# Reworking how the streamed adaLN modulation sums are reduced and transposed, and re-spacing the modulation steps across the layer-0 FFN chunks

A Trainium2 kernel in Tile, reviewed for correctness before it was run.

## The reference

~~~python
import jax, jax.numpy as jnp
from jax import lax
import numpy as np
D_MODEL = 1024
BATCH = 1
SEQ = 512
DEPTH = 2
GRID_W = 64
CTX_LEN = 256
N_HEADS = 16
HEAD_DIM = D_MODEL // N_HEADS
NA_ROWS = 8
NA_COLS = 16
CONV_WIDTH = 3
FFN_HIDDEN = -(-8 * D_MODEL // (3 * 256)) * 256
EPS = 1e-6
NEG_INF = -1e30
kernel_name = "hybrid_conv_natten_prefix_dit"
def _rms_norm(x, g):
    xf = x.astype(jnp.float32)
    y = xf * lax.rsqrt(jnp.mean(xf * xf, axis=-1, keepdims=True) + EPS)
    return (y * g.astype(jnp.float32)).astype(x.dtype)
def _modulate(h, shift, scale):
    return h * (1 + scale) + shift
def _swiglu(h, w_in, w_out):
    gate, up = jnp.split(h @ w_in, 2, axis=-1)
    return (jax.nn.silu(gate) * up) @ w_out
def _short_conv_mixer(h, w_in, conv_w, w_out):
    b_gate, c_gate, u = jnp.split(h @ w_in, 3, axis=-1)
    z = c_gate * u
    n = z.shape[1]
    pad = CONV_WIDTH // 2
    zp = jnp.pad(z, ((0, 0), (pad, pad), (0, 0)))
    zc = sum(conv_w[j] * zp[:, j:j + n] for j in range(CONV_WIDTH))
    return (b_gate * zc) @ w_out
def _qkv_heads(h, w_qkv, g_q, g_k):
    q, k, v = jnp.split(h @ w_qkv, 3, axis=-1)
    shp = h.shape[:-1] + (N_HEADS, HEAD_DIM)
    return _rms_norm(q.reshape(shp), g_q), _rms_norm(k.reshape(shp), g_k), v.reshape(shp)
def _neighbourhood_attention(h, hc, w_qkv, g_q, g_k, rpb, w_out, with_ctx_out):
    bsz, n, _ = h.shape
    rows = n // GRID_W
    kh = min(NA_ROWS, rows)
    scale = HEAD_DIM ** -0.5
    q, k, v = _qkv_heads(h, w_qkv, g_q, g_k)
    qc, kc, vc = _qkv_heads(hc, w_qkv, g_q, g_k)
    q_g = q.reshape(bsz, rows, GRID_W, N_HEADS, HEAD_DIM)
    k_g = k.reshape(bsz, rows, GRID_W, N_HEADS, HEAD_DIM)
    v_g = v.reshape(bsz, rows, GRID_W, N_HEADS, HEAD_DIM)
    col = jnp.arange(GRID_W)
    col_start = jnp.clip(col - NA_COLS // 2, 0, GRID_W - NA_COLS)
    col_ok = (col[None, :] >= col_start[:, None]) & (col[None, :] < col_start[:, None] + NA_COLS)
    dc = jnp.clip(col[None, :] - col[:, None] + NA_COLS - 1, 0, 2 * NA_COLS - 2)
    def row_block(r):
        r_start = jnp.clip(r - kh // 2, 0, rows - kh)
        q_r = lax.dynamic_index_in_dim(q_g, r, axis=1, keepdims=False)
        k_r = lax.dynamic_slice_in_dim(k_g, r_start, kh, axis=1)
        v_r = lax.dynamic_slice_in_dim(v_g, r_start, kh, axis=1)
        dr = r_start + jnp.arange(kh) - r + NA_ROWS - 1
        bias = rpb[:, dr][:, :, dc].astype(jnp.float32)
        bias = jnp.where(col_ok[None, None], bias, NEG_INF).transpose(0, 2, 1, 3)
        s_win = jnp.einsum('bqhd,brkhd->bhqrk', q_r, k_r,
                           preferred_element_type=jnp.float32) * scale + bias[None]
        s_ctx = jnp.einsum('bqhd,bchd->bhqc', q_r, kc,
                           preferred_element_type=jnp.float32) * scale
        s = jnp.concatenate([s_win.reshape(bsz, N_HEADS, GRID_W, kh * GRID_W), s_ctx], axis=-1)
        p = jax.nn.softmax(s, axis=-1).astype(v.dtype)
        p_win = p[..., :kh * GRID_W].reshape(bsz, N_HEADS, GRID_W, kh, GRID_W)
        p_ctx = p[..., kh * GRID_W:]
        return (jnp.einsum('bhqrk,brkhd->bqhd', p_win, v_r)
                + jnp.einsum('bhqc,bchd->bqhd', p_ctx, vc))
    o = lax.map(row_block, jnp.arange(rows))
    o = jnp.moveaxis(o, 0, 1).reshape(bsz, n, D_MODEL)
    y = o @ w_out
    if not with_ctx_out:
        return y, None
    sc = jnp.einsum('bqhd,bkhd->bhqk', qc, kc, preferred_element_type=jnp.float32) * scale
    pc = jax.nn.softmax(sc, axis=-1).astype(vc.dtype)
    oc = jnp.einsum('bhqk,bkhd->bqhd', pc, vc).reshape(bsz, hc.shape[1], D_MODEL)
    return y, oc @ w_out
def setup_inputs(seed: int = 0) -> dict:
    key = jax.random.key(seed)
    ks = jax.random.split(key, 18)
    D = D_MODEL
    n_conv = (DEPTH + 1) // 2
    n_attn = DEPTH // 2
    def nrm(k, shape):
        return jax.random.normal(k, shape, jnp.float32)
    def lin(k, shape, fan_in, gain=1.0):
        return nrm(k, shape) * (gain * fan_in ** -0.5)
    def norm_gain(k, shape):
        return 1.0 + 0.05 * nrm(k, shape)
    return {
        "x": nrm(ks[0], (BATCH, SEQ, D)),
        "c": nrm(ks[1], (BATCH, D)),
        "ctx": nrm(ks[2], (BATCH, CTX_LEN, D)),
        "c_ctx": nrm(ks[3], (D,)),
        "w_ada": lin(ks[4], (DEPTH, D, 6 * D), D, 0.5),
        "b_ada": 0.02 * nrm(ks[5], (DEPTH, 6 * D)),
        "norm_mix": norm_gain(ks[6], (DEPTH, D)),
        "norm_ffn": norm_gain(ks[7], (DEPTH, D)),
        "conv_w_in": lin(ks[8], (n_conv, D, 3 * D), D),
        "conv_w": lin(ks[9], (n_conv, CONV_WIDTH, D), CONV_WIDTH),
        "conv_w_out": lin(ks[10], (n_conv, D, D), D),
        "attn_w_qkv": lin(ks[11], (n_attn, D, 3 * D), D),
        "attn_q_norm": norm_gain(ks[12], (n_attn, HEAD_DIM)),
        "attn_k_norm": norm_gain(ks[13], (n_attn, HEAD_DIM)),
        "attn_rpb": 0.02 * nrm(ks[14], (n_attn, N_HEADS, 2 * NA_ROWS - 1, 2 * NA_COLS - 1)),
        "attn_w_out": lin(ks[15], (n_attn, D, D), D),
        "ffn_w_in": lin(ks[16], (DEPTH, D, 2 * FFN_HIDDEN), D),
        "ffn_w_out": lin(ks[17], (DEPTH, FFN_HIDDEN, D), FFN_HIDDEN),
    }
def reference(x, c, ctx, c_ctx, w_ada, b_ada, norm_mix, norm_ffn,
              conv_w_in, conv_w, conv_w_out,
              attn_w_qkv, attn_q_norm, attn_k_norm, attn_rpb, attn_w_out,
              ffn_w_in, ffn_w_out):
    for i in range(DEPTH):
        update_ctx = i < DEPTH - 1
        j = i // 2
        mod = jax.nn.silu(c) @ w_ada[i] + b_ada[i]
        mod_c = jax.nn.silu(c_ctx) @ w_ada[i] + b_ada[i]
        sh1, sc1, g1, sh2, sc2, g2 = jnp.split(mod[:, None, :], 6, axis=-1)
        sh1c, sc1c, g1c, sh2c, sc2c, g2c = jnp.split(mod_c, 6, axis=-1)
        h = _modulate(_rms_norm(x, norm_mix[i]), sh1, sc1)
        hc = _modulate(_rms_norm(ctx, norm_mix[i]), sh1c, sc1c)
        if i % 2 == 0:
            y = _short_conv_mixer(h, conv_w_in[j], conv_w[j], conv_w_out[j])
            yc = _short_conv_mixer(hc, conv_w_in[j], conv_w[j], conv_w_out[j]) if update_ctx else None
        else:
            y, yc = _neighbourhood_attention(h, hc, attn_w_qkv[j], attn_q_norm[j], attn_k_norm[j],
                                             attn_rpb[j], attn_w_out[j], update_ctx)
        x = x + g1 * y
        x = x + g2 * _swiglu(_modulate(_rms_norm(x, norm_ffn[i]), sh2, sc2), ffn_w_in[i], ffn_w_out[i])
        if update_ctx:
            ctx = ctx + g1c * yc
            ctx = ctx + g2c * _swiglu(_modulate(_rms_norm(ctx, norm_ffn[i]), sh2c, sc2c),
                                      ffn_w_in[i], ffn_w_out[i])
    return x
_drawn_inputs = setup_inputs
def setup_inputs(seed=0):
    import zlib
    import numpy as np
    out = dict(_drawn_inputs(seed))
    spreads = {}
    factors = {'ctx': 2.89, 'norm_ffn': 2.809, 'attn_q_norm': 8.0, 'attn_k_norm': 8.0, 'attn_rpb': 200.0}
    for name, (base, spread) in spreads.items():
        noise = np.random.default_rng([zlib.crc32(name.encode()), seed]).standard_normal(out[name].shape)
        drawn = base * np.exp(spread * noise) if base else spread * noise
        out[name] = __import__('jax').numpy.asarray(drawn.astype(out[name].dtype))
    for name, factor in factors.items():
        out[name] = (out[name] * factor).astype(out[name].dtype)
    return out
~~~

## The kernel before

This version passed the check below.

Parts that the change does not touch are left out, as marked.

~~~python
from contextlib import ExitStack, nullcontext
import numpy as np
import concourse.bass as bass
import concourse.tile as tile
from concourse import mybir
from concourse._compat import with_exitstack
F32 = mybir.dt.float32
F32R = mybir.dt.float32r
AF = mybir.ActivationFunctionType
ALU = mybir.AluOpType
AX = mybir.AxisListType
P = 128
D = 1024
KT = D // P
NX = 512
NC = 256
NH = 16
HD = 64
HID = 2816
HT = HID // P
EPS = 1e-6
BIG = 1e30
V_BADA, V_NMIX, V_NFFN, V_CONV, V_C, V_CC, V_QN, V_KN = 0, 96, 112, 128, 152, 160, 168, 169
V_N = 170
C_ID, C_IND, C_MASK = 0, 128, 160
MASK_AT = {0: (0, 192), 1: (192, 256), 2: (192, 256), 3: (448, 192)}
C_SEL = C_MASK + 640
C_N = C_SEL + 128
# ... lines 29 to 45 left out
):
    nc = tc.nc
    const = ctx.enter_context(tc.tile_pool(name="const", bufs=1))
    xr = ctx.enter_context(tc.tile_pool(name="xr", bufs=1))
    hx = ctx.enter_context(tc.tile_pool(name="hx", bufs=1))
    wp = ctx.enter_context(tc.tile_pool(name="wp", bufs=3))
    nrm = ctx.enter_context(tc.tile_pool(name="nrm", bufs=2))
    psum = ctx.enter_context(tc.tile_pool(name="psum", bufs=1, space=bass.MemoryType.PSUM))
    rings, turn = {}, {}
    def deal(**uses):
        rings.clear()
        rings.update(uses)
    def bank(use, name):
        ring = rings[use]
        turn[use] = turn.get(use, -1) + 1
        return psum.tile([P, 512], F32, name=name, tag=f"b{ring[turn[use] % len(ring)]}")
    vt = const.tile([P, V_N], F32, name="vt")
    nc.sync.dma_start(out=vt, in_=vec)
    ct = const.tile([P, C_SEL], F32, name="ct")
    nc.scalar.dma_start(out=ct[:, :C_MASK], in_=cst[:, :C_MASK])
    ident = ct[:, C_ID:C_ID + P]
    ind = ct[:, C_IND:C_IND + 32]
    sel = const.tile([P, P], F32R, name="sel")
    sel_raw = nrm.tile([P, P], F32, name="sel_raw", tag="y", bufs=1)
    nc.scalar.dma_start(out=sel_raw, in_=cst[:, C_SEL:])
    nc.vector.tensor_copy(out=sel, in_=sel_raw)
    ones = const.tile([P, 32], F32, name="ones")
    nc.vector.memset(ones, 1.0)
    ones2 = const.tile([P, 2, 32], F32, name="ones2")
    nc.vector.memset(ones2, 0.0)
    nc.vector.memset(ones2[:, 0, 0:1], 1.0)
    nc.vector.memset(ones2[:, 1, 1:2], 1.0)
    eps = const.tile([P, 1], F32, name="eps")
    nc.vector.memset(eps, EPS)
    pick = const.tile([P, 4], F32, name="pick")
    nc.gpsimd.memset(pick, 0.0)
    for j in range(4):
        nc.gpsimd.memset(pick[32 * j:32 * j + 1, j:j + 1], 1.0)
    mod = [const.tile([P, 2, 48], F32, name=f"mod{i}") for i in range(2)]
    gains = {(0, 0): const.tile([P, 2, KT], F32, name="gain00")}
    x_t = [xr.tile([P, NX], F32, name=f"x{f}") for f in range(KT)]
    cc = [xr.tile([P, NX], F32, name=f"c{f}", tag=f"o{f}") for f in range(KT // 2)]
    c_t = [cc[f % 4][:, f // 4 * NC:(f // 4 + 1) * NC] for f in range(KT)]
    class Group:
        def __init__(self, key, tiles, cond, c0, n):
            self.key, self.cond, self.c0, self.n = key, cond, c0, n
            self.tiles = [t[:, c0:c0 + n] for t in tiles]
        def of(self, operand):
            return [[t[:, self.c0:self.c0 + self.n] for t in part] for part in operand]
    X, C = Group("x", x_t, 0, 0, NX), Group("c", c_t, 1, 0, NC)
    XA, XB = Group("x", x_t, 0, 0, NX // 2), Group("x", x_t, 0, NX // 2, NX // 2)
    FULL = {"x": X, "c": C}
    def in_order(inst):
        return tc.keep_in_program_order(inst)
    def load_set():
        return tc.keep_in_program_order(nc.scalar.add_instruction(mybir.InstLoadActFuncSet(
            name=nc.get_next_instruction_name(), engine=mybir.EngineType.Activation, act_func_set_id=6)))
    def behind(inst, prev):
        tc.add_manual_dep(inst, prev.name, mybir.DependencyInfo(
            mybir.DependencyClass.NoSync, mybir.DependencyReason.DATA), reason="order")
    def split(hi, lo, src, after=None, ordered=False):
        pinned = in_order if ordered else lambda m: m
        a = pinned(nc.scalar.copy(out=hi, in_=src))
        b = pinned(nc.vector.tensor_tensor(out=lo, in0=src, in1=hi.bitcast(F32), op=ALU.subtract))
        for m, prev in zip((a, b), after or ()):
            behind(m.ins, prev)
        return a.ins, b.ins
    hold = {}
    class Stream:
# ... lines 115 to 118 left out
        def _emit(self):
            key, half, src, nk, wide = self.items[len(self.done)]
            if key not in self.blocks:
                raw = wp.tile([P, 2048], F32, name="raw", tag="raw")
# ... lines 123 to 127 left out
            wh = wp.tile([P, 8 * P], F32R, name="wh", tag="wh")
            wl = wp.tile([P, 8 * P], F32R, name="wl", tag="wl")
# ... lines 130 to 143 left out
    def single(key, w, r0, nk, c0):
        return [(key, 0, w[r0:r0 + nk * P, c0:c0 + P].rearrange("(k p) c -> p k c", p=P), nk, P)]
    def mm3_steps(outs, ws, hi, lo, step=0, first=True, last=True):
        nk = len(hi)
        for k in range(nk):
            for i, (part, src) in enumerate(((0, hi), (1, hi), (0, lo)) if len(outs) > 1 else ((0, hi), (0, lo), (1, hi))):
                for ps, w in zip(outs, ws):
                    m = nc.tensor.matmul(ps, w[k][part], src[k], start=(first and k == i == 0),
                                         stop=(last and k == nk - 1 and i == 2))
                    if mm3_steps.pin or mm3_steps.pin_all:
                        in_order(m)
                        mm3_steps.pin = False
                    if k == i == 0:
                        mm3_steps.begun.append(m.ins)
                    mm3_steps.last = m.ins
            if step and k % step == step - 1 and k < nk - 1:
                yield k
    mm3_steps.begun, mm3_steps.pin, mm3_steps.pin_all = [], False, False
    def mm3(outs, ws, hi, lo, hooks=None, first=True, last=True):
        mm3_steps.begun = []
        for k in mm3_steps(outs, ws, hi, lo, 1 if hooks else 0, first, last):
            if hooks and k in hooks:
                hooks[k]()
                mm3_steps.pin = True
    class Ada:
        def __init__(self, pool, cs):
# ... lines 170 to 172 left out
        def first_load(self, k0, n, part):
            nk = 8 // n
            raw = wp.tile([P, 2048], F32, name="raw", tag="raw")
            raw = raw.rearrange("p (k w c) -> p k w c", k=nk, w=2)
            for w in range(2):
                c0 = w * D + k0 * P
                in_order(nc.sync.dma_start(
                    out=raw[:, :, w, :], in_=w_ada[0, part * nk * P:(part + 1) * nk * P, c0:c0 + n * P].rearrange(
                        "(k p) c -> p k c", p=P)))
            return raw
        def first_sum(self, n, part, raw):
# ... lines 184 to 186 left out
            for j in range(4):
                for k in range(part * nk, part * nk + nk):
                    kk = k - part * nk
                    in_order(nc.tensor.matmul(
                        self.ps[32 * j:32 * j + 32, :wd], self.cs[:, k, :], raw[:, kk, j // 2, j % 2 * wd:(j % 2 + 1) * wd],
                        start=(k == 0), stop=(k == KT - 1)))
        def first_finish(self, k0, n):
            wd = n // 2 * P
            row = nrm.tile([P, 512], F32, name="row", tag="row", bufs=1)
            nc.scalar.copy(out=row[:, :wd], in_=self.ps[:, :wd])
            tp = bank("ada", "ada_tp")
            for s in range(n // 2):
                in_order(nc.tensor.transpose(out=tp[:, s * P:(s + 1) * P], in_=row[:, s * P:(s + 1) * P],
                                             identity=ident))
            tv = tp[:, :wd].rearrange("p (s w j m) -> p w j s m", s=n // 2, w=2, j=2)
            def cols(v):
                return v.rearrange("p (w k) -> p w k", w=2)[:, :, k0:k0 + n].rearrange("p w (j s) -> p w j s", j=2)
            for cond in range(2):
                nc.vector.tensor_tensor(out=cols(mod[0][:, cond, 0:16]), in0=tv[:, :, :, :, cond],
                                        in1=cols(vt[:, V_BADA:V_BADA + 16]), op=ALU.add)
                nc.vector.scalar_tensor_tensor(
                    out=gains[(0, 0)][:, cond, k0:k0 + n], in0=mod[0][:, cond, 8 + k0:8 + k0 + n], scalar=1.0,
                    in1=vt[:, V_NMIX + k0:V_NMIX + k0 + n], op0=ALU.add, op1=ALU.mult)
        def also(self):
            self.flush()
            self.step()
        def step(self, n=1):
            for _ in range(n):
                if self.pos < len(self.steps):
                    self._step(*self.steps[self.pos])
                    self.pos += 1
        def _step(self, i, q, half):
            raw = wp.tile([P, 2048], F32, name="raw", tag="raw")
            raw = raw.rearrange("p (k c) -> p k c", k=4)
            nc.sync.dma_start(out=raw, in_=w_ada[i, half * 512:(half + 1) * 512, q * 512:(q + 1) * 512].rearrange(
                "(k p) c -> p k c", p=P))
            both = i == 0 or q < 4
            if half == 0:
                self.flush()
                self.acc = [self.pool.tile([P, 512], F32, name=f"aa{c}", tag=f"aa{c}{q % 2}", bufs=1) for c in range(1 + both)]
            for kk in range(4):
                k = half * 4 + kk
                for c in range(1 + both):
                    w = self.cs[:, k, c:c + 1]
                    acc = self.acc[c]
                    if c == 0:
                        if k == 0:
                            nc.vector.tensor_scalar(out=acc, in0=raw[:, kk, :], scalar1=w, scalar2=None, op0=ALU.mult)
                        else:
                            nc.vector.scalar_tensor_tensor(out=acc, in0=raw[:, kk, :], scalar=w, in1=acc,
                                                           op0=ALU.mult, op1=ALU.add)
                    elif k == 0:
                        nc.scalar.activation(out=acc, in_=raw[:, kk, :], func=AF.Copy, scale=w)
                    else:
                        pr = nrm.tile([P, 512], F32, name="pr", tag="t")
                        nc.scalar.activation(out=pr, in_=raw[:, kk, :], func=AF.Copy, scale=w)
                        nc.gpsimd.tensor_tensor(out=acc, in0=acc, in1=pr, op=ALU.add)
            if half == 0:
                return
            self.todo.append((i, q, both, self.acc))
        def flush(self):
            if len(self.todo) < 2:
                return
            two, self.todo = self.todo, []
            i, q, both, _ = two[0]
            self.ps = bank("ada", "ada_ps")
            for c in range(1 + both):
                for j, (_, _, _, accs) in enumerate(two):
                    in_order(nc.tensor.matmul(self.ps[32 * j:32 * j + 32, :], ones2[:, c, :], accs[c],
                                              start=(c == 0), stop=(c == both)))
            self.finish(i, q // 2)
        def finish(self, i, g):
            row = nrm.tile([P, 512], F32, name="row", tag="row", bufs=1)
            nc.scalar.copy(out=row[0:64, :], in_=self.ps[0:64, :])
            tp = bank("ada", "ada_tp")
            for s in range(4):
                in_order(nc.tensor.transpose(out=tp[:, s * 64:(s + 1) * 64], in_=row[0:64, s * P:(s + 1) * P],
                                             identity=ident[0:64, 0:64]))
            tv = tp[:, 0:256].rearrange("p (s j m) -> p j s m", s=4, j=2)
            ba = vt[:, V_BADA + i * 48 + g * 8:V_BADA + i * 48 + g * 8 + 8].rearrange("p (j s) -> p j s", j=2)
            conds = range(2 if i == 0 or g < 2 else 1)
            for cond in conds:
                nc.vector.tensor_tensor(
                    out=mod[i][:, cond, g * 8:g * 8 + 8].rearrange("p (j s) -> p j s", j=2),
                    in0=tv[:, :, :, cond], in1=ba, op=ALU.add)
            if g not in (1, 4):
                return
            which = 0 if g == 1 else 1
            base = V_NMIX if which == 0 else V_NFFN
            gt = const.tile([P, 2, KT], F32, name=f"gain{i}{which}")
            for cond in conds:
                nc.vector.scalar_tensor_tensor(
                    out=gt[:, cond, :], in0=mod[i][:, cond, g * 8:g * 8 + 8], scalar=1.0,
                    in1=vt[:, base + i * KT:base + (i + 1) * KT], op0=ALU.add, op1=ALU.mult)
            gains[(i, which)] = gt
    def modv(i, cond, which, f):
        return mod[i][:, cond, which * 8 + f:which * 8 + f + 1]
    def newton(v, y):
        nc.vector.tensor_tensor(out=v, in0=v, in1=y, op=ALU.mult)
        nc.vector.scalar_tensor_tensor(out=v, in0=v, scalar=-0.5, in1=y, op0=ALU.mult, op1=ALU.mult)
        return nc.vector.scalar_tensor_tensor(out=y, in0=v, scalar=1.5, in1=y, op0=ALU.add, op1=ALU.mult)
    def rsqrt(v, y):
        nc.scalar.activation(out=y, in_=v, func=AF.Ln)
        nc.scalar.activation(out=y, in_=y, func=AF.Exp, scale=-0.5)
        newton(v, y)
    def operand(key):
        n = FULL[key].n
        return [[hx.tile([P, n], F32R, name=f"h{key}{part}{f}", tag=f"h{key}{part}{f}") for f in range(KT)]
                for part in "hl"]
    class Norm:
        def __init__(self, grp, i, which, slot, apart=1):
            self.grp, self.i, self.which, self.slot, self.apart, self.parts = grp, i, which, slot, apart, []
            self.a = nrm.tile([P, grp.n], F32, name=f"acc{slot}", tag=f"acc{slot}", bufs=1)
            self.bc, self.done = None, {}
        def square(self, f, eng):
            src, n = self.grp.tiles[f], self.grp.n
            if f == 0 and eng is nc.vector:
                eng.tensor_tensor(out=self.a, in0=src, in1=src, op=ALU.mult)
                return
# ... lines 306 to 308 left out
            sq = nrm.tile([P, NX], F32, name="sq", tag="sq")[:, :n]
            if f == 1 and eng is nc.vector:
                eng.tensor_tensor(out=sq, in0=src, in1=src, op=ALU.mult)
            else:
                nc.scalar.activation(out=sq, in_=src, func=AF.Square)
            if f < KT - self.apart:
                eng.tensor_tensor(out=self.a, in0=self.a, in1=sq, op=ALU.add)
            else:
                self.parts.append(sq)
        def stats(self, use="mm", ordered=True, urgent=False):
            ch = self.grp.n // 4
            v = nrm.tile([P, P], F32, name="v", tag="v", bufs=1)[:, :ch]
            self.y = nrm.tile([P, P], F32, name="y", tag="y", bufs=1)[:, :ch]
            with tc.high_priority() if urgent else nullcontext():
                st = bank(use, "st")
                for p, part in enumerate([self.a] + self.parts):
                    for j in range(4):
                        m = nc.tensor.matmul(st[32 * j:32 * j + 32, 0:ch], ones, part[:, j * ch:(j + 1) * ch],
                                             start=(p == 0), stop=(p == self.apart))
                        if ordered:
                            tc.keep_in_program_order(m)
                nc.vector.tensor_scalar(out=v, in0=st[:, 0:ch], scalar1=1.0 / D, scalar2=EPS,
                                        op0=ALU.mult, op1=ALU.add)
                nc.scalar.activation(out=self.y, in_=st[:, 0:ch], func=AF.Ln, scale=1.0 / D, bias=eps)
                e = nc.scalar.activation(out=self.y, in_=self.y, func=AF.Exp, scale=-0.5)
                self.ready = (e.ins, newton(v, self.y).ins)
        def spread(self, use="mm", ordered=True):
            ch = self.grp.n // 4
            self.bc = bank(use, "bc")
            for j in range(4):
                m = nc.tensor.matmul(self.bc[:, j * ch:(j + 1) * ch], pick[:, j:j + 1].to_broadcast([P, P]), self.y,
                                     start=True, stop=True)
                if ordered:
                    tc.keep_in_program_order(m)
        def apply(self, out, use="mm", ordered=True, urgent=False, tiles=range(KT)):
            grp, i, which = self.grp, self.i, self.which
            n, cond = grp.n, grp.cond
            his, los = grp.of(out)
            with tc.high_priority() if urgent else nullcontext():
                if self.bc is None:
                    self.spread(use, ordered)
                bc = self.bc
                for f in tiles:
                    t = nrm.tile([P, NX], F32, name="t", tag="t")[:, :n]
                    sh = modv(i, cond, 3 * which, f)
                    nc.vector.scalar_tensor_tensor(out=t, in0=grp.tiles[f], scalar=gains[(i, which)][:, cond, f:f + 1],
                                                   in1=bc[:, :n], op0=ALU.mult, op1=ALU.mult)
                    a = nc.scalar.activation(out=his[f], in_=t, func=AF.Identity, bias=sh)
                    b = nc.vector.scalar_tensor_tensor(out=los[f], in0=t, scalar=sh, in1=his[f].bitcast(F32),
                                                       op0=ALU.add, op1=ALU.subtract)
                    self.done[f] = (a.ins, b.ins)
    def residual_tile(i, gate, f, grp, w, src, norm, hooks=None):
# ... lines 361 to 364 left out
    def residual_add(i, gate, f, grp, ps, norm):
        nc.vector.scalar_tensor_tensor(out=grp.tiles[f], in0=ps, scalar=modv(i, grp.cond, gate, f),
                                       in1=grp.tiles[f], op0=ALU.mult, op1=ALU.add)
        if norm is not None:
            norm.square(f, nc.gpsimd)
    def residual(stream, i, gate, groups, srcs, norms=None, out=None, use="ada", along=None):
        tail = 2 if len(groups) == 2 and norms else 0
        ws = {}
        for f in range(KT):
            ws[f] = stream.next()
            for g, grp in enumerate(groups):
                if g == 0 or f < KT - tail:
                    residual_tile(i, gate, f, grp, ws[f], srcs[g], norms and norms[g])
            if along and f in along:
                along[f]()
        if not tail:
            return
        mm3_steps.pin_all = True
        for f, hooks in ((KT - 2, {5: lambda: norms[0].stats(use, urgent=True)}), (KT - 1, {3: lambda: norms[0].spread(use)})):
            residual_tile(i, gate, f, groups[1], ws[f], srcs[1], norms[1], hooks)
        mm3_steps.pin_all = False
        norms[0].apply(out, use, urgent=True)
        hold.update({1: norms[0].ready, 2: norms[0].done[3]})
    def swiglu(tmp, ap_, i, groups, hs, chunks, ada=None, begin=None, norms=None, out=None, end=None, begin_norm=None):
        w_in, w_out = ffn_w_in[i], ffn_w_out[i]
        items, t0 = [], 0
        for ci, n_t in enumerate(chunks):
            for pr in range(n_t // 2):
                c = (t0 + 2 * pr) * P
                g = block(((ci, pr), "g"), w_in, 0, KT, c)
                u = block(((ci, pr), "u"), w_in, 0, KT, HID + c)
                items += [g[0], u[0], g[1], u[1]]
            for fp in range(KT // 2):
                items += block(((ci, "o", fp), ""), w_out, t0 * P, n_t, fp * 256)
            t0 += n_t
        st = Stream(items)
        def gate(g, pg, pu, srcs):
            n = groups[g].n
            sg = tmp.tile([P, NX], F32, name="sg", tag="ta")[:, :n]
            nc.scalar.activation(out=sg, in_=pg[:, :n], func=AF.Silu)
            nc.vector.tensor_tensor(out=sg, in0=pu[:, :n], in1=sg, op=ALU.mult)
            ah = ap_.tile([P, n], F32R, name=f"ah{g}", tag=f"ah{g}")
            al = ap_.tile([P, n], F32R, name=f"al{g}", tag=f"al{g}")
# ... lines 408 to 410 left out
        for ci, n_t in enumerate(chunks):
            srcs = [([], []) for _ in groups]
            tt = 0
            if ci == 0 and begin is not None:
                ws = [st.next() for _ in range(2)]
                pss, prev = {}, {}
                def in_turn(g):
                    for m in mm3_steps.begun if g in prev else ():
                        behind(m, prev[g])
                    prev[g] = mm3_steps.last
                for g, sub, hooks, hooks3 in begin:
                    c0, c1 = sub.c0, sub.c0 + sub.n
                    if g not in pss:
                        pss[g] = [bank("mm", "ps") for _ in range(3)]
                    mm3_steps.pin_all = g == 0 and sub.n == NX
                    if len(groups) > 1 and g == 1:
                        begin_norm.apply(hs[1])
                    for part in (((0, 1),) if hooks else ((0,), (1,))):
# ... lines 429 to 437 left out
                        if grp.n == sub.n:
                            mm3([pss[g][2][:, :grp.n]], [ws[2]], *grp.of(hs[g]), hooks3)
                if begin[0][1].n < groups[0].n:
                    mm3([pss[0][2]], [ws[2]], *groups[0].of(hs[0]))
                if ada is not None:
                    ada.flush()
                wu = st.next()
                for g, grp in enumerate(groups):
                    pu = bank("mm", "ps")
                    mm3([pu[:, :grp.n]], [wu], *grp.of(hs[g]))
                    gate(g, pss[g][2], pu, srcs)
                tt = 2
                if ada is not None:
                    ada.step(2)
            while tt < n_t:
                wg, wu = st.next(), st.next()
                for g, grp in enumerate(groups):
                    pg, pu = bank("mm", "ps"), bank("mm", "ps")
                    hi, lo = grp.of(hs[g])
                    mm3([pg[:, :grp.n]], [wg], hi, lo)
                    if ada is not None and g == 0 and tt > 2:
                        ada.flush()
                    mm3([pu[:, :grp.n]], [wu], hi, lo)
                    gate(g, pg, pu, srcs)
                if ada is not None:
                    ada.step()
                tt += 1
            last = ci == len(chunks) - 1
            if last and end is not None:
                norms, out = end()
            along = {0: ada.also, 2: ada.also, 4: ada.also, 6: ada.flush} if ada is not None and not last else None
            residual(st, i, 5, groups, srcs, norms if last else None, out, along=along)
    deal(mm=list(range(6)), aux=[6], ada=[7])
    with ExitStack() as l0:
        tmp = l0.enter_context(tc.tile_pool(name="tmp0", bufs=2))
        ap0 = l0.enter_context(tc.tile_pool(name="ap0", bufs=8))
        cs = tmp.tile([P, KT, 32], F32, name="cs", bufs=1)
        nc.vector.memset(cs, 0.0)
        nc.scalar.activation(out=cs[:, :, 0], in_=vt[:, V_C:V_C + KT], func=AF.Silu)
        nc.scalar.activation(out=cs[:, :, 1], in_=vt[:, V_CC:V_CC + KT], func=AF.Silu)
        ada = Ada(tmp, cs)
        load_set()
        nX, nC = Norm(X, 0, 0, 0), Norm(C, 0, 0, 1)
        w_in = conv_w_in[0]
        items = []
        for pr in range(1, KT // 2):
            c, u, b = [block((pr, part), w_in, 0, KT, part * D + pr * 256) for part in (1, 2, 0)]
            items += [c[0], u[0], b[0], c[1], u[1], b[1]]
        for pr in range(KT // 2):
            items += block((("o", pr), ""), conv_w_out[0], 0, KT, pr * 256)
        st = Stream(items)
        hs = [operand("x"), operand("c")]
        groups = [X, C]
        srcs = [([], []), ([], [])]
        def conv(g, grp, f, pc, pu, pb):
            n, pad = grp.n, 8 if g == 0 else 1
            cg = tmp.tile([P, NX], F32, name="cg", tag="ta")[:, :n]
            nc.scalar.copy(out=cg, in_=pc)
            z = tmp.tile([P, NX + 16], F32, name="z", tag="tb")[:, :n + 2 * pad]
            nc.vector.tensor_tensor(out=z[:, pad:pad + n], in0=pu, in1=cg, op=ALU.mult)
# ... lines 498 to 503 left out
            a = tmp.tile([P, NX], F32, name="a", tag="ta")[:, :n]
            nc.vector.tensor_scalar(out=a, in0=z[:, pad:pad + n], scalar1=wv[1], scalar2=None, op0=ALU.mult)
            nc.vector.scalar_tensor_tensor(out=a, in0=z[:, 0:n], scalar=wv[0], in1=a, op0=ALU.mult, op1=ALU.add)
            nc.vector.scalar_tensor_tensor(out=a, in0=z[:, 2 * pad:2 * pad + n], scalar=wv[2], in1=a,
                                           op0=ALU.mult, op1=ALU.add)
            nc.vector.tensor_tensor(out=a, in0=pb, in1=a, op=ALU.mult)
            ah = ap0.tile([P, n], F32R, name=f"ah{g}", tag=f"ah{g}")
            al = ap0.tile([P, n], F32R, name=f"al{g}", tag=f"al{g}")
# ... lines 512 to 514 left out
        def first_weights(q, j):
            part = (1, 2, 0)[j]
            if q < 2:
                raw = wp.tile([P, 8 * P], F32, name="fraw", tag="wh" if q == 0 else "wl")
            elif j == 2:
                raw = tmp.tile([P, 512], F32, name="fraw", tag=f"aa{q - 2}0", bufs=1)
            elif q == 2:
                raw = tmp.tile([P, NX], F32, name="fraw", tag="ta")
            else:
                raw = tmp.tile([P, NX + 16], F32, name="fraw", tag="tb")
            raw = raw[:, :512].rearrange("p (k c) -> p k c", k=2)
            in_order(nc.sync.dma_start(
                out=raw, in_=w_in[2 * q * P:2 * (q + 1) * P, part * D:part * D + 256].rearrange(
                    "(k p) c -> p k c", p=P)))
            if q < 2:
                wh, wl = (ap0.tile([P, NX], F32R, name=nm, tag=nm) for nm in ("ah0", "al0"))
            else:
                if q == 2:
                    late[j] = [wp.tile([P, 8 * P], F32R, name=nm, tag=nm) for nm in ("wh", "wl")]
# ... lines 534 to 539 left out
        for f in range(KT):
            in_order(nc.sync.dma_start(out=x_t[f], in_=xT[f * P:(f + 1) * P, :]))
        for f in range(KT):
            nX.square(f, nc.vector)
# ... lines 544 to 549 left out
        pss = [[bank("mm", "ps") for _ in range(2)] for _ in range(3)]
        mm3_steps.pin_all = True
        for q in range(4):
            k0 = 2 * q
# ... lines 554 to 569 left out
            else:
                for f in range(KT):
                    in_order(nc.sync.dma_start(out=c_t[f], in_=ctxT[f * P:(f + 1) * P, :]))
                in_order(nc.sync.dma_start(out=ct[:, C_MASK:], in_=cst[:, C_MASK:C_SEL]))
                for f in range(KT):
                    nC.square(f, nc.gpsimd)
            def products(j, hooks=None):
                w = [half[k0:k0 + 2] for half in ws[j]]
                mm3(pss[j], w, *[part[k0:k0 + 2] for part in hs[0]], hooks, q == 0, q == 3)
            products(0, None if q < 3 else {0: lambda: nC.stats("aux", urgent=True)})
            if q < 3:
                ada.first_sum(2, 0, araw[0])
# ... lines 582 to 588 left out
        mm3_steps.pin_all = False
        nC.apply(hs[1], urgent=True)
        for f in range(2):
            conv(0, X, f, *[pss[j][f] for j in range(3)])
# ... lines 593 to 595 left out
        for f in range(2):
            conv(1, C, f, *[cps[j][f] for j in range(3)])
        ada.step()
        deal(mm=list(range(7)), ada=[7])
        for f in range(2, KT):
            pss = [[bank("mm", "ps")[:, :grp.n] for _ in range(3)] for grp in groups]
            for j in range(3):
                w = st.next()
                for g, grp in enumerate(groups):
                    mm3([pss[g][j]], [w], *grp.of(hs[g]))
                if j == 1:
                    ada.flush()
            for g, grp in enumerate(groups):
                conv(g, grp, f, *pss[g])
            ada.step(2 if f == 2 else 1)
        norms, hs = [Norm(X, 0, 1, 0), Norm(C, 0, 1, 1)], [operand("x"), operand("c")]
        residual(st, 0, 2, groups, srcs, norms, hs[0], along={0: ada.also, 1: ada.also, 2: ada.also, 3: ada.also, 5: ada.flush})
        norms1, hs1 = [], [operand("x"), operand("c")]
        def end():
            ada.flush()
            load_set()
            norms1.extend([Norm(X, 1, 0, 0), Norm(C, 1, 0, 1)])
            return norms1, hs1[0]
        nC = norms[1]
        swiglu(tmp, ap0, 0, groups, hs, (6, 8, 8), ada,
               [(0, X, {3: nC.stats, 5: nC.spread}, None), (1, C, None, None)], end=end, begin_norm=nC)
    deal(mm=[0, 1, 2], s=[3, 4], tp=[5, 6], op=[7])
    NK = NC + NX + 64
    with ExitStack() as l1:
        pa = l1.enter_context(tc.tile_pool(name="pa", bufs=2))
        po = l1.enter_context(tc.tile_pool(name="po", bufs=1))
# ... lines 627 to 629 left out
        sqc = nrm.tile([P, NX], F32, name="sqc", tag="acc0", bufs=1)
# ... lines 631 to 639 left out
        qls = [[pa.tile([P, NX], F32R, name=f"ql{t}{a}", tag=f"ql{t}{a}", bufs=1) for a in range(2)] for t in range(2)]
# ... lines 641 to 643 left out
        def project(pr, r):
            wq, wk, wv = st.next(), st.next(), st.next() if pr else None
            q_sb = pa.tile([P, NX], F32, name="q_sb", tag="q_sb", bufs=1)
            k_sb = pa.tile([P, NC + NX], F32, name="k_sb", tag="k_sb", bufs=1)
            v_sb = pa.tile([P, NC + NX], F32, name="v_sb", tag="v_sb", bufs=1)
            r.update(q_sb=q_sb, k_sb=k_sb, v_sb=v_sb, pr=pr)
            bias = pa.tile([P, 2, 256], F32, name="bias", tag="bias", bufs=1)
            nc.scalar.dma_start(out=bias, in_=rpb[2 * pr:2 * pr + 2].rearrange("h q k -> q h k"))
            def take(ps, n, dst, gain, sq):
                if sq is None:
                    nc.scalar.copy(out=dst, in_=ps[:, :n])
                    return
                nc.scalar.activation(out=sq[:, :n], in_=ps[:, :n], func=AF.Square)
                nc.scalar.activation(out=dst, in_=ps[:, :n], func=AF.Copy, scale=gain)
            sq_q = nrm.tile([P, NX], F32, name="sq", tag="sq")
            sq_k = nrm.tile([P, NX], F32, name="sq", tag="sq")
            jobs = [(wq, NX, q_sb, g8, sq_q), (wk, NX, k_sb[:, NC:], kn, sq_k), (wv, NX, v_sb[:, NC:], None, None)]
            if pr == 0:
                pss = [bank("mm", "ps") for _ in range(3)]
                nC = norms1[1]
                mm3_steps.pin_all = True
                mm3(pss[:2], [wq, wk], *hs1[0], {4: lambda: nC.stats("tp")})
                mm3_steps.pin_all = False
                wv = st.next()
                mm3(pss[2:], [wv], *hs1[0], {1: lambda: nC.apply(hs1[1], "tp")})
                jobs[2] = (wv,) + jobs[2][1:]
                for ps, (_, n, dst, gain, sq) in zip(pss, jobs):
# ... lines 671 to 683 left out
            stt = bank("mm", "stt")
            for row, sq in ((0, sq_q), (32, sq_k), (64, sqc)):
                nc.tensor.matmul(stt[row:row + 32, :], ind, sq, start=True, stop=True)
            v = nrm.tile([P, 512], F32, name="rv", tag="row", bufs=1)[0:96]
            nc.vector.tensor_scalar(out=v, in0=stt[0:96, :], scalar1=1.0 / HD, scalar2=EPS, op0=ALU.mult, op1=ALU.add)
            r["v"] = v
            if pr < KT - 1:
                nb = pa.tile([P, 2, 640], F32, name="nb", tag="nb", bufs=1)
                at = {(a, b): nb[:, a, MASK_AT[b][0]:sum(MASK_AT[b])] for a in range(2) for b in (0, 1, 3)}
            else:
                nb = [hx.tile([P, NX], F32, name=f"nb{t}", tag=f"hx{t}") for t in ("h6", "l6", "h7")]
# ... lines 695 to 703 left out
        def operands(r):
            q_sb, k_sb, v_sb, v = r["q_sb"], r["k_sb"], r["v_sb"], r["v"]
            y = nrm.tile([P, 512], F32, name="ry", tag="t")[0:96]
# ... lines 707 to 709 left out
            yh = nrm.tile([P, 512], F32R, name="yh", tag="row", bufs=1)[0:96]
            yl = nrm.tile([P, 512], F32R, name="yl", tag="t")[0:96]
            st.hold[5] = split(yh, yl, y)
            vv = pa.tile([P, 7, P], F32, name="vv", tag="vv")
            t1 = bank("mm", "t1")
            vx = v_sb[:, NC:]
            edge = nrm.tile([P, 192], F32, name="edge", tag="v", bufs=1)
# ... lines 717 to 734 left out
            qh = [pa.tile([P, NX], F32R, name=f"qh{a}", tag=f"qh{a}") for a in range(2)]
            ks = [pa.tile([P, NK], F32R, name=f"ks{a}", tag=f"ks{a}") for a in range(2)]
# ... lines 737 to 747 left out
        TILES = {0: [(0, 5), (P, 6), (NC + 64, 0), (NC, 3)], 1: [(0, 5), (P, 6), (NC, 0), (NC + P, 1)],
# ... lines 749 to 751 left out
        def scores(r, b, a):
# ... lines 753 to 760 left out
            mn = pa.tile([P, 4], F32, name="mn", tag="mn", bufs=4)
# ... lines 762 to 765 left out
            pt = pa.tile([P, 512], F32, name="pt", tag="pt")
# ... lines 767 to 771 left out
        def turned(b, pt):
            tp = bank("tp", "tp")
            tps = pa.tile([P, 512], F32, name="tps", tag="tps")
# ... lines 775 to 789 left out
        def split_o(f, c0=0, c1=NX):
            if c0 == 0:
                for p, lst in enumerate(osrc):
                    if f < KT - 2:
                        lst.append(hx.tile([P, NX], F32R, name=f"hx{'hl'[p]}{f}", tag=f"hx{'hl'[p]}{f}"))
                    else:
                        tag, n = (("q_sb", NX), ("k_sb", NC + NX), ("v_sb", NC + NX), ("bias", NX))[2 * (f - KT + 2) + p]
                        lst.append(pa.tile([P, n], F32R, name=f"os{p}{f}", tag=tag, bufs=1)[:, :NX])
            split(osrc[0][f][:, c0:c1], osrc[1][f][:, c0:c1], o_t[f][:, c0:c1])
        last, norms = [], []
        def load_last():
            raw = wp.tile([P, 2048], F32, name="raw", tag="raw").rearrange("p (k c) -> p k c", k=2)
            nc.sync.dma_start(out=raw, in_=attn_w_out[0, (KT - 2) * P:KT * P, :].rearrange("(k p) c -> p k c", p=P))
            for k in range(2):
                for c in range(4):
                    hi, lo = (hx.tile([P, NC], F32R, name=f"hc{part}{4 * k + c}", tag=f"hc{part}{4 * k + c}")
# ... lines 806 to 822 left out
        o_t += [(xr if f < 4 else po).tile([P, NX], F32, name=f"o{f}", tag=f"o{f}") for f in range(KT)]
# ... lines 824 to 875 left out
    with ExitStack() as l2:
        tmp = l2.enter_context(tc.tile_pool(name="tmp2", bufs=3))
        ap2 = l2.enter_context(tc.tile_pool(name="ap2", bufs=10))
# ... lines 879 to 900 left out
def kernel(x, c, ctx, c_ctx, w_ada, b_ada, norm_mix, norm_ffn, conv_w_in, conv_w, conv_w_out,
# ... lines 902 to 907 left out
    vec = np.concatenate([
        _feat(f(b_ada)), _feat(f(norm_mix)), _feat(f(norm_ffn)), _feat(f(conv_w)), _feat(f(c)), _feat(f(c_ctx)),
        np.tile(f(attn_q_norm)[0], 2)[:, None], np.tile(f(attn_k_norm)[0], 2)[:, None]], axis=1)
# ... lines 911 to 919 left out
    for name, a in ins.items():
        a = np.ascontiguousarray(a)
        arrays[f"in_{name}_dram"] = a
        args.append(nc.dram_tensor(f"in_{name}_dram", a.shape, mybir.dt.from_np(a.dtype), kind="ExternalInput").ap())
    args.append(nc.dram_tensor("out_0_dram", (D, NX), F32, kind="ExternalOutput").ap())
# ... lines 925 to 930 left out
~~~

## The change

The reduction of the modulation accumulators drops the two-column selector `ones2` and its accumulating matmul pairs. Each accumulator now gets its own 32-partition quadrant of the PSUM bank from one matmul against `ones`, and `finish` transposes 128 rows (64 where only the x condition is needed) and picks one column per quadrant. In the FFN loop, the modulation step after the last tile of a chunk is moved into the following output projection, where `along` now spreads four steps instead of three. The aim is fewer dependent TensorE instructions and a smoother load on the vector, scalar and Pool engines.

~~~diff
--- before.py
+++ after.py
@@ -70,12 +70,8 @@
     nc.scalar.dma_start(out=sel_raw, in_=cst[:, C_SEL:])
     nc.vector.tensor_copy(out=sel, in_=sel_raw)
     ones = const.tile([P, 32], F32, name="ones")
     nc.vector.memset(ones, 1.0)
-    ones2 = const.tile([P, 2, 32], F32, name="ones2")
-    nc.vector.memset(ones2, 0.0)
-    nc.vector.memset(ones2[:, 0, 0:1], 1.0)
-    nc.vector.memset(ones2[:, 1, 1:2], 1.0)
     eps = const.tile([P, 1], F32, name="eps")
     nc.vector.memset(eps, EPS)
     pick = const.tile([P, 4], F32, name="pick")
     nc.gpsimd.memset(pick, 0.0)
@@ -249,27 +245,26 @@
                 return
             two, self.todo = self.todo, []
             i, q, both, _ = two[0]
             self.ps = bank("ada", "ada_ps")
-            for c in range(1 + both):
-                for j, (_, _, _, accs) in enumerate(two):
-                    in_order(nc.tensor.matmul(self.ps[32 * j:32 * j + 32, :], ones2[:, c, :], accs[c],
-                                              start=(c == 0), stop=(c == both)))
+            for r, acc in enumerate(acc for _, _, _, accs in two for acc in accs):
+                in_order(nc.tensor.matmul(self.ps[32 * r:32 * r + 32, :], ones, acc, start=True, stop=True))
             self.finish(i, q // 2)
         def finish(self, i, g):
             row = nrm.tile([P, 512], F32, name="row", tag="row", bufs=1)
-            nc.scalar.copy(out=row[0:64, :], in_=self.ps[0:64, :])
+            nr = P if i == 0 or g < 2 else P // 2
+            nc.scalar.copy(out=row[0:nr, :], in_=self.ps[0:nr, :])
             tp = bank("ada", "ada_tp")
             for s in range(4):
-                in_order(nc.tensor.transpose(out=tp[:, s * 64:(s + 1) * 64], in_=row[0:64, s * P:(s + 1) * P],
-                                             identity=ident[0:64, 0:64]))
-            tv = tp[:, 0:256].rearrange("p (s j m) -> p j s m", s=4, j=2)
+                in_order(nc.tensor.transpose(out=tp[:, s * nr:(s + 1) * nr], in_=row[0:nr, s * P:(s + 1) * P],
+                                             identity=ident[0:nr, 0:nr]))
+            tv = tp[:, 0:4 * nr].rearrange("p (s j c m) -> p j s c m", s=4, j=2, m=32)
             ba = vt[:, V_BADA + i * 48 + g * 8:V_BADA + i * 48 + g * 8 + 8].rearrange("p (j s) -> p j s", j=2)
             conds = range(2 if i == 0 or g < 2 else 1)
             for cond in conds:
                 nc.vector.tensor_tensor(
                     out=mod[i][:, cond, g * 8:g * 8 + 8].rearrange("p (j s) -> p j s", j=2),
-                    in0=tv[:, :, :, cond], in1=ba, op=ALU.add)
+                    in0=tv[:, :, :, cond, 0], in1=ba, op=ALU.add)
             if g not in (1, 4):
                 return
             which = 0 if g == 1 else 1
             base = V_NMIX if which == 0 else V_NFFN
@@ -458,15 +453,15 @@
                     if ada is not None and g == 0 and tt > 2:
                         ada.flush()
                     mm3([pu[:, :grp.n]], [wu], hi, lo)
                     gate(g, pg, pu, srcs)
-                if ada is not None:
+                if ada is not None and tt < n_t - 1:
                     ada.step()
                 tt += 1
             last = ci == len(chunks) - 1
             if last and end is not None:
                 norms, out = end()
-            along = {0: ada.also, 2: ada.also, 4: ada.also, 6: ada.flush} if ada is not None and not last else None
+            along = {0: ada.also, 1: ada.step, 3: ada.also, 5: ada.also, 6: ada.flush} if ada is not None and not last else None
             residual(st, i, 5, groups, srcs, norms if last else None, out, along=along)
     deal(mm=list(range(6)), aux=[6], ada=[7])
     with ExitStack() as l0:
         tmp = l0.enter_context(tc.tile_pool(name="tmp0", bufs=2))
~~~

## The check

The check is the build for the chip, then a run in the instruction-level simulator with its race detector on. The run must end, and the outputs must be finite and agree with the reference within bounds. The ways it can end:

A. it passes
B. a data race: two accesses to the same memory (SBUF, PSUM or DRAM) that nothing orders, a PSUM bank conflict among them
C. a semaphore race: a wait that different increments can meet, or an increment or clear that is not ordered with a wait and can change what the wait sees
D. deadlock or hang: instructions wait on each other for ever, whether the build finds the cycle, the simulator stops, or the run times out
E. NaN or inf turns up in an output or on the way
F. wrong values: finite, but they differ from the reference by more than the check allows
G. a read of memory that was never written or still holds another tile's data, or an access out of bounds
H. the build refuses the kernel: no space, an operand or instruction that the hardware rules do not allow, or a check of the builder such as low-precision accumulation
I. the chip stops the program with an error

## The review, before the run

**Reduction layout.** The generator in `flush` visits j outside and c inside, so with both conditions r = 2j + c fills quadrants 0, 32, 64 and 96. With one condition r = j fills 0 and 32. `nr = P if i == 0 or g < 2 else P // 2` matches `both = i == 0 or q < 4`, since g = q // 2. Only written rows are copied into `row`.

**Matmul flags and partitions.** Each quadrant gets one `start=True, stop=True` matmul. The PSUM page says the written-bits are cleared per bank and quadrant, so the four do not disturb each other. `Norm.stats` and `first_sum` already write at partition 96. Safe.

**Transpose and view.** 4·nr is 512 or 256 fp32 columns, at most one bank. `"p (s j c m) -> p j s c m"` with s=4, j=2, m=32 infers c=2 or c=1. Element `[..., cond, 0]` sits at s·nr + j·nr/2 + 32·cond, the correct quadrant. `ident[0:nr, 0:nr]` fits. Safe.

**Bank 7 and `row`.** `ada_ps` and `ada_tp` share the one-bank ring as before, ordered by the copy into `row`. The `row` tag still has one slot. Safe.

**Numerics.** The accumulators are still summed by fp32 matmuls against exact ones. No shown line still uses `ones2`.

**Accumulator reuse.** `_step` flushes at `half == 0`, so `todo` never exceeds two entries and r never exceeds 3. The `aa{c}{q%2}` slots are released by that flush. Safe.

**Step count.** This is the doubtful place. Layer 0 takes q = 0..3 through the `first_*` path, leaving q = 4..11, or 16 half-steps. Layer 1 needs q = 0..11, or 24. The total is 40.

Before the FFN the shown code issues 1 (`ada.step()`), then 2+1+1+1+1+1 = 7 in the f loop, then 4 `also` calls in the conv residual. That is 12, exactly layer 0's groups 2, 3 and 4, and the flush at f = 5 closes group 4.

The FFN therefore has to supply 28:
- Old: chunk 0 gives 2+4+3 = 9, chunk 1 gives 8+3 = 11, chunk 2 gives 8. Total 28. The last step fell on the last tile of chunk 2, and the `ada.flush()` in `end()` closed the final pair.
- New: chunk 0 gives 2+3+4 = 9, chunk 1 gives 7+4 = 11, chunk 2 gives 7. Total 27.

`tt < n_t - 1` also drops the step in the last chunk, but `along` is built only when `not last`, so nothing replaces it there.

Following layer 1 in chunk 2: tt 0..3 do q = 8 and 9. At tt = 4 the flush closes group 4 and (10,0) runs. Then (10,1) runs at tt = 5 and (11,0) at tt = 6. Tile 7 issues nothing.

In `end()`, `todo` holds only q = 10, so `if len(self.todo) < 2: return` fires. Step (1, 11, 1) never runs, and `finish(1, 5)` is never called. No later code drives `ada`, whose pool closes with `l0`.

**Consequence.** `mod[1][:, 0, 40:48]` is never written. Layer 1's FFN residual reads it through `modv(i, grp.cond, gate, f)` with gate 5, as the scalar of `residual_add`. `mod1` is a persistent one-slot `const` tile, so these are never-written bytes, which the simulator holds as NaN, rather than another tile's data. Every final x tile is updated with that gate, so NaN reaches the output. The same event could be reported as a never-written read.

**Earlier deadlines.** Layer 0's gate 5 is complete at tt = 3 of chunk 0 and flushed at tt = 4, before its residual. Layer 1's groups 0 and 1 are flushed by chunk 1, tt = 3. Only the last group is lost.

**Remaining doubt.** An `ada.step` inside the left-out lines would give slack. The old placement argues against it: the flush at f = 5 of the conv residual, the one at f = 6 of chunk 1 and the one in `end()` each close a pair exactly when 12 steps precede the FFN.

Least trusted: `if ada is not None and tt < n_t - 1:` in the last chunk.

A 0.15, B 0.01, C 0.01, D 0.02, E 0.52, F 0.03, G 0.23, H 0.02, I 0.01.

Forecast: E

## The result

The version read memory that it had not written, or went out of bounds.

~~~text
RuntimeError: Attempt to read data for sbuf tensor mod1_92 (id: 14) accessed memory that's uninitialized
~~~

## The repair

A later version passed the same check. Against the failing version:

~~~diff
--- before.py
+++ after.py
@@ -448,19 +448,19 @@
                 wg, wu = st.next(), st.next()
                 for g, grp in enumerate(groups):
                     pg, pu = bank("mm", "ps"), bank("mm", "ps")
                     hi, lo = grp.of(hs[g])
                     mm3([pg[:, :grp.n]], [wg], hi, lo)
                     if ada is not None and g == 0 and tt > 2:
                         ada.flush()
                     mm3([pu[:, :grp.n]], [wu], hi, lo)
                     gate(g, pg, pu, srcs)
-                if ada is not None and tt < n_t - 1:
+                if ada is not None and (tt < n_t - 1 or ci == len(chunks) - 1):
                     ada.step()
                 tt += 1
             last = ci == len(chunks) - 1
             if last and end is not None:
                 norms, out = end()
             along = {0: ada.also, 1: ada.step, 3: ada.also, 5: ada.also, 6: ada.flush} if ada is not None and not last else None
             residual(st, i, 5, groups, srcs, norms if last else None, out, along=along)
     deal(mm=list(range(6)), aux=[6], ada=[7])
     with ExitStack() as l0:
~~~

## Why

The fault is one missing modulation step at the end of the layer-0 FFN. The change replaced `if ada is not None:` before `ada.step()` with `if ada is not None and tt < n_t - 1:`. In the same edit `along` grew from three steps to four, to give back the step taken from the last tile. However, `along` is built only under `not last`, so the last chunk loses its step and gets nothing in return.

With chunks `(6, 8, 8)` the FFN's steps are as follows.

- Before: chunk 0 has 2 + 4 + 3 = 9, chunk 1 has 8 + 3 = 11, chunk 2 has 8. The sum is 28.
- After: chunk 0 has 2 + 3 + 4 = 9, chunk 1 has 7 + 4 = 11, chunk 2 has 7. The sum is 27.

Modulation columns 0 to 15 of layer 0 go through the `first_*` path. That leaves q = 4..11 of layer 0 and q = 0..11 of layer 1, two halves each, or 40 steps. The shown code issues 1 after the first two conv tiles, 7 in the `for f in range(2, KT)` loop and 4 in the conv residual, which is 12. The FFN must supply the other 28.

If the list runs in that order, the last chunk starts at layer 1, q = 8, first half. Tiles tt = 0..6 run (8,0), (8,1), (9,0), (9,1), (10,0), (10,1) and (11,0). At tt = 7 the guard is false and (11,1) never runs. Only the second half reaches `self.todo.append((i, q, both, self.acc))`, so `todo` holds q = 10 alone when `end()` calls `ada.flush()`. The test `if len(self.todo) < 2:` returns, and `finish(1, 5)` is never called.

That call is the only shown writer of `mod[1][:, 0, 40:48]`. `modv(i, grp.cond, gate, f)` with layer 1 and gate 5 addresses exactly those columns, as the scalar of `residual_add`. The rest of `mod[1]` that layer 1 needs was written earlier. The simulator therefore stops with "sbuf tensor mod1_92 (id: 14) accessed memory that's uninitialized".

The repair is the one changed line, `if ada is not None and (tt < n_t - 1 or ci == len(chunks) - 1):`. It restores the step at tt = 7 of the last chunk and brings the sum back to 28. (11,1) runs, `todo` holds two entries, and the flush in `end()` writes the gate. This is a cure: the missing values are computed and the outputs agreed with the reference.

The repair leaves the rest of the change as it was: the quadrant-per-accumulator `flush`, the `nr`-row transposes and the five-dimensional view in `finish`, the removal of `ones2`, and the new `along`. That version passed, so none of these makes the kernel fail once the last chunk has its step back.

The evidence does not settle everything. The lines that build `self.steps`, some lines around the first conv tiles and the layer-1 FFN call are left out. The tool message names the tensor but neither the columns nor the instruction. The total of 40 and the identity of the reader are inferred. They fit the fact that adding back a single step makes the check pass.

## On a chip

Yes, it would do harm: the missing step leaves the layer-1 FFN gate uncomputed, so each final x tile would be updated with whatever those SBUF bytes happened to hold, and wrong output would follow unless they happened to hold the right values. This rests on the code; no run shows it on a chip, and what the bytes would contain is not shown.

## The review in hindsight

The review named the cause: 27 steps against 28, no replacement in the last chunk because `along` needs `not last`, the early return in `flush`, and the unwritten `mod[1][:, 0, 40:48]` read as gate 5. The step that decided it was adding up the steps of every chunk instead of accepting that the fourth step in `along` balances the one removed.

It chose another letter, E, with G at 0.23. The slip is in "never-written bytes, which the simulator holds as NaN, rather than another tile's data", followed by "so NaN reaches the output". It assumed that the NaN fill would be what shows first. The question was how the kernel fails first, and the read of unwritten bytes in `residual_add` comes before any value made from them. The review itself noted that "the same event could be reported as a never-written read", but did not let that order decide the forecast.

Its clearing of the new reduction layout, the transposes and the view was right: the later version keeps them and passes.

## What to carry to other kernels

When work that is drained a step at a time inside a loop is re-spaced, add up the steps over all trips, and treat the last trip separately if the replacement sits under a `not last` condition. A drain that works in pairs can return quietly with one entry left, so check that the final flush finds a full pair. When part of a tile is never written before an instruction reads it, this check can stop at that read, as it did here, before any NaN shows in the output.
